# Transformer block: modulation, long convolution, differential attention, product-key experts

A Trainium2 kernel in raw Bass, and a series of changes to it. Each change is traced through the code, then its result is given.

The kernel runs one transformer block as a sequence of stages, and each stage is an `nc.Block()` with one program per engine over a shared SBUF `arena`. The sync engine streams weights, the tensor engine multiplies into the four banks of `psA` under `a_full` and `a_free`, and `psB` serves most of the other products. The projection stage also sums the modulation products in `acc`, writes them as rows of `mod_rows` in HBM, and the output stage later broadcasts those rows. The last stage picks 16 experts per head with `choose`, gathers their rows into 16 slots and adds them up on the vector engine. Semaphores order the work between the engines, and on the vector engine `Chain.link` makes each linked step wait for its own increment.

## The inputs

The reference program's inputs, by name, type and shape:

~~~text
x: float32 [1, 256, 2048]
c: float32 [1, 2048]
ctx: float32 [1, 256, 2048]
c_ctx: float32 [2048]
w_mod: float32 [1, 2048, 12288]
b_mod: float32 [1, 12288]
norm_pre_mix: float32 [1, 2048]
norm_post_mix: float32 [1, 2048]
norm_pre_ffn: float32 [1, 2048]
norm_post_ffn: float32 [1, 2048]
w_in: float32 [1, 2048, 10240]
hy_conv_w: float32 [1, 3, 3072]
hy_conv_b: float32 [1, 3072]
filt_w1: float32 [1, 33, 64]
filt_b1: float32 [1, 64]
filt_w2: float32 [1, 64, 64]
filt_b2: float32 [1, 64]
filt_w3: float32 [1, 64, 64]
filt_b3: float32 [1, 64]
filt_w_out: float32 [1, 64, 2048]
filt_freq: float32 [1, 64]
hy_bias: float32 [1, 1024]
da_lambda: float32 [1, 4, 64]
da_subln: float32 [1, 128]
w_hy_out: float32 [1, 1024, 2048]
w_da_out: float32 [1, 1024, 2048]
w_o: float32 [1, 2048, 2048]
peer_w_q: float32 [1, 2048, 2048]
peer_keys: float32 [1, 2, 8, 128, 128]
peer_u: float32 [1, 16384, 2048]
peer_v: float32 [1, 16384, 2048]
~~~

## The kernel

This version passes the check below. Parts that the changes do not touch are left out, as marked.

~~~python
from contextlib import ExitStack
import math
import numpy as np
import concourse.bass as bass
from concourse import mybir
F32 = mybir.dt.float32
U32 = mybir.dt.uint32
I32 = mybir.dt.int32
ALU = mybir.AluOpType
ACT = mybir.ActivationFunctionType
AX = mybir.AxisListType
P = 128
ARENA_KB = 204
D = 2048
SEQ = 256
CTX = 256
TT = SEQ // P
KD = D // P
C = D // 2
KC = C // P
GRID_W = 64
EPS = 1e-6
HEADS = 8
HD = 64
KV = CTX + SEQ
Q_OFF = 3 * C
K_OFF = Q_OFF + C
V_OFF = K_OFF + C
GATE_OFF = V_OFF + C
IN_COLS = GATE_OFF + 2 * D
N_MOD = 6
LAM_INIT = 0.8 - 0.6 * math.exp(0.0)
FILT_EMB = 33
FILT_ORDER = 64
PEER_HEADS = 8
N_KEYS = 128
N_EXPERTS = N_KEYS * N_KEYS
TOPK = 16
DK_HALF = 128
HP = 2 * PEER_HEADS
N = 512
KH = 8
RING = 4
SLOTS = 16
LOWEST = -3.0e38
TWO_PI_HI = 6.28125
TWO_PI_LO = 2.0 * math.pi - 6.28125
ROUND = 1.5 * 2.0 ** 23
MODULATE_END = 2 * (2 * D // N)
PROJECT_END = MODULATE_END + 2 * (2 * C // N) + 2 * (4 * C // N)
ATTEND_END = PROJECT_END + 2 * (2 * D // N)
BRANCH_END = ATTEND_END + 2 * (D // N)
OUT_END = BRANCH_END + 2 * (D // N)
ALL_END = OUT_END + 2 * (D // N)
V_C, V_CCTX, V_NORM, V_BSH, V_BSC = 0, 16, 32, 48, 64
def constants():
# ... lines 57 to 71 left out
    inv = 10000.0 ** (-np.arange(half, dtype=f64) / half)
    row = np.repeat(np.arange(SEQ // GRID_W), GRID_W)[:, None] * inv
    col = np.tile(np.arange(GRID_W), SEQ // GRID_W)[:, None] * inv
    cos = np.concatenate([np.cos(row), np.cos(row), np.cos(col), np.cos(col)], axis=1)
    sin = np.concatenate([-np.sin(row), np.sin(row), -np.sin(col), np.sin(col)], axis=1)
    f = lambda a: np.ascontiguousarray(a, dtype=np.float32)
    return {
# ... lines 79 to 82 left out
        "k_iota": f(np.tile(np.arange(TOPK), (P, 1))),
# ... lines 84 to 86 left out
    def full(name, col, banks):
        halves.append((name, 0, col, True, False, banks))
        halves.append((name, KH * P, col, False, True, banks))
# ... lines 90 to 104 left out
def uses(halves):
    bank, partial, found = 0, 0, []
    for _, _, _, _, ends, banks in halves:
        if ends:
            found.append((bank, 1, bank + banks))
            bank += banks
        else:
            partial += 1
            found.append((bank, 0, partial))
    return found
class Chain:
    def __init__(self, eng, sem, base=0):
        self.eng, self.sem, self.base, self.n = eng, sem, base, 0
    def link(self, ins, then=None):
        ins.then_inc(self.sem, 1)
        self.n += 1
        self.eng.wait_ge(self.sem, self.base + self.n)
        if then is not None:
            self.eng.sem_inc(then, 1)
def rsqrt(nc, ch, x, y, tmp):
    ch.link(nc.vector.tensor_scalar(tmp.bitcast(I32), x.bitcast(I32), 1, None, ALU.logical_shift_right))
    ch.link(nc.vector.tensor_scalar(y.bitcast(I32), tmp.bitcast(I32), -1.0, 1597463007.0, ALU.mult, ALU.add))
    for _ in range(4):
        ch.link(nc.vector.tensor_tensor(tmp, x, y, ALU.mult))
        ch.link(nc.vector.tensor_tensor(tmp, tmp, y, ALU.mult))
        ch.link(nc.vector.tensor_scalar(tmp, tmp, -0.5, 1.5, ALU.mult, ALU.add))
        ch.link(nc.vector.tensor_tensor(y, y, tmp, ALU.mult))
def build(nc, io, out):
    with ExitStack() as whole:
        def sem(name):
            return whole.enter_context(nc.semaphore(name))
        def scratch(name, shape):
            return nc.dram_tensor(name, shape, F32).ap()
        mod_rows = scratch("mod_rows", (4, D))
        filt_spec = scratch("filt_spec", (P, 4, C))
        shifted = scratch("shifted", (SEQ + 2, 3 * C))
        psA = whole.enter_context(nc.psum_tensor("psA", [P, 4, N], F32))
        psB = whole.enter_context(nc.psum_tensor("psB", [P, 4, N], F32))
        arena = whole.enter_context(nc.sbuf_tensor("arena", [P, ARENA_KB * 256], F32))
        ident = whole.enter_context(nc.sbuf_tensor("ident", [P, P], F32))
        ones = whole.enter_context(nc.sbuf_tensor("ones", [P, 1], F32))
        cols = whole.enter_context(nc.sbuf_tensor("cols", [P, 80], F32))
        small = whole.enter_context(nc.sbuf_tensor("small", [P, 8 + 4 * HD], F32))
# ... lines 148 to 198 left out
        with ExitStack() as st:
# ... lines 200 to 228 left out
            def _(sp):
                sp.dma_start(vecs[V_C:V_C + 16, :], io["c"].rearrange("a (k p) -> (a k) p", p=P)).then_inc(s_vec, 16)
                sp.dma_start(vecs[V_CCTX:V_CCTX + 16, :], io["c_ctx"].rearrange("(k p) -> k p", p=P)).then_inc(s_vec, 16)
                sp.dma_start(vecs[V_NORM:V_NORM + 16, :], io["norm_pre_mix"].rearrange("a (k p) -> (a k) p", p=P)).then_inc(s_vec, 16)
                sp.dma_start(vecs[V_BSH:V_BSH + 32, :],
                             io["b_mod"][:, 0:2 * D].rearrange("a (k p) -> (a k) p", p=P)).then_inc(s_vec, 16)
                sp.dma_start(ident[:], io["k_ident"]).then_inc(s_con, 16)
                stream(sp, 0, 2)
                for i in range(4):
                    sp.dma_start(xin[:, i, :], x_rows[i]).then_inc(s_x[i], 16)
                stream(sp, 2, 4)
                stream(sp, 4, MODULATE_END + RING)
# ... lines 241 to 273 left out
            def _(pool):
                nc.gpsimd.memset(ones[:], 1.0).then_inc(s_ones, 1)
                for t in range(TT):
                    if t:
                        pool.wait_ge(s_hf, 4)
                    pool.dma_start(window[:, 0, :], io["k_window"][t * P:(t + 1) * P, :]).then_inc(s_win, 16)
                    pool.dma_start(window[:, 1, :], io["k_window_b"][t * P:(t + 1) * P, :]).then_inc(s_win, 16)
# ... lines 281 to 334 left out
            def _(v):
# ... lines 336 to 338 left out
                def sine_argument(layer):
# ... lines 340 to 346 left out
                    ch.link(nc.vector.scalar_tensor_tensor(arg[:, 0, :], arg[:, 1, :], -TWO_PI_LO, arg[:, 0, :], ALU.mult, ALU.add))
                    nc.vector.tensor_scalar(arg[:, 0, :], arg[:, 0, :], 3.1415925, -3.1415925, ALU.min, ALU.max).then_inc(s_fa, 1)
                sine_argument(0)
                for i in range(4):
# ... lines 351 to 354 left out
                    rsqrt(nc, ch, rstd[:, i:i + 1], rtmp[:, 0:1], rtmp[:, 1:2])
                    nc.vector.tensor_scalar(xin[:, i, :], xin[:, i, :], rtmp[:, 0:1], None, ALU.mult).then_inc(s_norm, 1)
                    if i < 2:
                        sine_argument(i + 1)
# ... lines 359 to 380 left out
                v.wait_ge(s_xe, 16)
                for r, dst in ((0, uT), (1, uctxT)):
                    for k in range(KD):
                        nc.vector.tensor_scalar(dst[:, k, :], dst[:, k, :], gain[:, r, k:k + 1], shift[:, r, k:k + 1],
                                                ALU.mult, ALU.add).then_inc(s_mod, 1)
        with ExitStack() as st:
# ... lines 387 to 392 left out
            z_tmp = at(176, TT, N)
            wm = at(180, 2, 2, C)
            acc = at(196, 2, C)
            rope = at(180, 2, TT, HD)
            H_CHUNKS = 3 * C // N
            KV_CHUNKS = 2 * C // N
            VECS = 4
            s_wm = [sem("s_wm0"), sem("s_wm1")]
            s_wmu, s_acc, s_mrow, s_mcopy = sem("s_wmu"), sem("s_acc"), sem("s_mrow"), sem("s_mcopy")
            s_mout, s_mfree = sem("s_mout"), sem("s_mfree")
            s_zero, s_zout, s_pout, s_shift, s_taps, s_conv = (sem("s_zero"), sem("s_zout"), sem("s_pout"),
                                                               sem("s_shift"), sem("s_taps"), sem("s_conv"))
            s_rope, s_v2, s_v2m = sem("s_rope"), sem("s_v2"), sem("s_v2m")
            block = st.enter_context(nc.Block())
            first_bank = place[MODULATE_END][0]
            kv_bank = first_bank
            hy_bank = kv_bank + KV_CHUNKS * 2 * TT
            q_bank = hy_bank + H_CHUNKS * TT
            @block.sync
            def _(sp):
                n = MODULATE_END + RING
                for i in range(8 * VECS * 2):
                    vec, half, kp = i // 16, (i // 8) % 2, i % 8
                    if i >= 2:
                        sp.wait_ge(s_wmu, i - 1)
                    col = (2 + vec) * D + half * C
                    sp.dma_start(wm[:, i % 2, :, :],
                                 io["w_mod"][0, 2 * kp * P:2 * (kp + 1) * P, col:col + C].rearrange("(k p) n -> p k n", p=P)
                                 ).then_inc(s_wm[i % 2], 16)
                    if i % 8 == 7:
                        stream(sp, n, n + 1)
                        n += 1
                stream(sp, n, PROJECT_END + RING)
            @block.scalar
            def _(act):
                act.sem_inc(s_mfree, 2)
                def evacuate(bank, dst):
                    act.wait_ge(a_full, bank + 1)
                    return nc.scalar.activation(dst, psA[:, bank % 4, :], ACT.Copy).then_inc(a_free, 1)
                def mod_row_out(i):
                    act.wait_ge(s_mrow, i + 1)
                    nc.scalar.activation(acc[0:1, i % 2, :], psB[0:1, 2 * (i % 2):2 * (i % 2) + 2, :].rearrange("p a n -> p (a n)"),
                                         ACT.Copy).then_inc(s_mcopy, 1)
                    act.wait_ge(s_mcopy, i + 1)
                    act.dma_start(mod_rows[i // 2:i // 2 + 1, (i % 2) * C:(i % 2 + 1) * C], acc[0:1, i % 2, :]).then_inc(s_mout, 16)
                    act.wait_ge(s_mout, 16 * (i + 1))
                    act.sem_inc(s_mfree, 1)
                for j in range(KV_CHUNKS):
                    dst = (k_all, v_all)[j // 2]
                    for i in range(2 * TT):
                        evacuate(kv_bank + 2 * TT * j + i, dst[:, i, (j % 2) * N:(j % 2 + 1) * N])
                    if j:
                        mod_row_out(2 * j - 2)
                        mod_row_out(2 * j - 1)
                for j in range(H_CHUNKS):
                    if j:
                        act.wait_ge(s_conv, j)
                        act.wait_ge(s_pout, 16 * j)
                    for t in range(TT):
                        evacuate(hy_bank + TT * j + t, p_in[:, t, :])
                    if j == 0:
                        mod_row_out(2 * KV_CHUNKS - 2)
                        mod_row_out(2 * KV_CHUNKS - 1)
                for j in range(C // N):
                    for t in range(TT):
                        evacuate(q_bank + TT * j + t, q_lat[:, t, j * N:(j + 1) * N])
            @block.gpsimd
            def _(pool):
                nc.gpsimd.memset(z_tmp[0:3, :, :], 0.0).then_inc(s_zero, 1)
                pool.wait_ge(s_zero, 1)
                zeros = z_tmp[0:3, :, :].rearrange("p t n -> p (t n)")
                pool.dma_start(shifted[0, :].rearrange("(a n) -> a n", n=C), zeros).then_inc(s_zout, 16)
                pool.dma_start(shifted[SEQ + 1, :].rearrange("(a n) -> a n", n=C), zeros).then_inc(s_zout, 16)
                pool.wait_ge(s_zout, 32)
                for j in range(H_CHUNKS):
                    cs = slice(j * N, (j + 1) * N)
                    if j:
                        pool.wait_ge(s_conv, j)
                    pool.dma_start(taps, io["hy_conv_w"][0, :, cs].partition_broadcast(P)).then_inc(s_taps, 16)
                    pool.dma_start(tap_bias, io["hy_conv_b"][0, cs].partition_broadcast(P)).then_inc(s_taps, 16)
                    pool.wait_ge(a_free, hy_bank + TT * (j + 1))
                    pool.dma_start(shifted[1:SEQ + 1, cs].rearrange("(t p) n -> p t n", p=P), p_in).then_inc(s_pout, 16)
                    pool.wait_ge(s_pout, 16 * (j + 1))
                    pool.dma_start(p_prev, shifted[0:SEQ, cs].rearrange("(t p) n -> p t n", p=P)).then_inc(s_shift, 16)
                    pool.dma_start(p_next, shifted[2:SEQ + 2, cs].rearrange("(t p) n -> p t n", p=P)).then_inc(s_shift, 16)
                    if j == 0:
                        pool.wait_ge(s_acc, 2 * VECS)
                        pool.dma_start(rope[:, 0, :, :], io["k_rope_cos"].rearrange("(t p) d -> p t d", p=P)).then_inc(s_rope, 16)
                        pool.dma_start(rope[:, 1, :, :], io["k_rope_sin"].rearrange("(t p) d -> p t d", p=P)).then_inc(s_rope, 16)
            @block.tensor
            def _(pe):
                def token_tile(src, t, half):
                    return lambda k: src[:, half * KH + k, t * P:(t + 1) * P]
                def mod_sum(i):
                    pe.wait_ge(s_acc, i + 1)
                    if i >= 2:
                        pe.wait_ge(s_mcopy, i - 1)
                    for q in range(2):
                        last = nc.tensor.matmul(psB[0:1, 2 * (i % 2) + q, :], ones[:], acc[:, i % 2, q * N:(q + 1) * N],
                                                start=True, stop=True)
                    last.then_inc(s_mrow, 1)
                n = MODULATE_END
                for j in range(KV_CHUNKS):
                    for half in range(2):
                        gemm_half(pe, n, [token_tile(uT, t, half) for t in range(TT)]
                                  + [token_tile(uctxT, t, half) for t in range(TT)])
                        n += 1
                    if j:
                        mod_sum(2 * j - 2)
                        mod_sum(2 * j - 1)
                for j in range(H_CHUNKS + C // N):
                    for half in range(2):
                        gemm_half(pe, n, [token_tile(uT, t, half) for t in range(TT)])
                        n += 1
                    if j == 0:
                        mod_sum(2 * KV_CHUNKS - 2)
                        mod_sum(2 * KV_CHUNKS - 1)
            @block.vector
            def _(v):
                MOD_LINKS = KD
                with v.Fori(0, VECS) as vec:
                    for half in range(2):
                        ch = Chain(v, s_v2m, (2 * vec + half) * MOD_LINKS)
                        for kp in range(8):
                            v.wait_ge(s_wm[kp % 2], (vec * 8 + half * 4 + kp // 2 + 1) * 16)
                            if kp == 0:
                                v.wait_ge(s_mfree, 2 * vec + half + 1)
                            for j in range(2):
                                k = 2 * kp + j
                                if k == 0:
                                    ins = nc.vector.tensor_scalar(acc[:, half, :], wm[:, 0, 0, :], cols[:, 0:1], None, ALU.mult)
                                else:
                                    ins = nc.vector.scalar_tensor_tensor(acc[:, half, :], wm[:, kp % 2, j, :], cols[:, k:k + 1],
                                                                         acc[:, half, :], ALU.mult, ALU.add)
                                ch.link(ins)
                            v.sem_inc(s_wmu, 1)
                        assert ch.n == MOD_LINKS
                        v.sem_inc(s_acc, 1)
                ch = Chain(v, s_v2)
                def rotate(x, t):
# ... lines 533 to 543 left out
                def over_tiles(w):
                    return w.unsqueeze(1).broadcast_to((P, TT, N))
                for j in range(H_CHUNKS):
# ... lines 547 to 559 left out
                    else:
                        ch.link(nc.vector.tensor_tensor(hy_x0[:, :, cs], z_tmp, bias, ALU.add))
                    v.sem_inc(s_conv, 1)
                    if j == 2:
                        v.wait_ge(s_rope, 32)
# ... lines 565 to 570 left out
        with ExitStack() as st:
# ... lines 572 to 586 left out
            def _(act):
                act.dma_start(dft[:, 0, :, :], io["k_cos"].rearrange("(t p) f -> p t f", p=P)).then_inc(s_spec, 16)
                act.dma_start(dft[:, 1, :, :], io["k_sin"].rearrange("(t p) f -> p t f", p=P)).then_inc(s_spec, 16)
                act.dma_start(spec, filt_spec).then_inc(s_spec, 16)
                act.dma_start(idft[:, 0, :, :], io["k_icos"].rearrange("(t p) f -> p t f", p=P)).then_inc(s_spec, 16)
                act.dma_start(idft[:, 1, :, :], io["k_isin"].rearrange("(t p) f -> p t f", p=P)).then_inc(s_spec, 16)
                act.dma_start(small[:, 8:8 + 4 * HD], io["da_lambda"][0].rearrange("a d -> (a d)").partition_broadcast(P)).then_inc(s_lam, 16)
                for h in range(HEADS):
                    act.wait_ge(s_kt, 2 * h + 1)
                    nc.scalar.activation(kT[:, h, :], psA[:, (2 * h) % 4, :], ACT.Copy).then_inc(s_kte, 1)
                    act.wait_ge(s_kt, 2 * h + 2)
                    nc.scalar.activation(qT[:, h, :], psA[:, (2 * h + 1) % 4, 0:SEQ], ACT.Copy).then_inc(s_kte, 1)
                for n in range(2 * TT):
                    act.wait_ge(s_yt, n + 1)
                    t, kq = n // 2, n % 2
                    nc.scalar.activation(y_hyT[:, 4 * kq:4 * kq + 4, t * P:(t + 1) * P],
                                         psA[:, n, :].rearrange("p (k t) -> p k t", k=4), ACT.Copy).then_inc(s_yt_e, 1)
                act.wait_ge(s_lsum, 1)
                nc.scalar.activation(lam_exp, lam_sum, ACT.Exp).then_inc(s_lexp, 1)
# ... lines 606 to 646 left out
            def _(v):
                ch = Chain(v, s_v3)
                for nh, ps in ((0, psA), (1, psB)):
                    v.wait_ge(s_uf, 2)
                    cs = slice(nh * N, (nh + 1) * N)
                    for f in range(TT):
                        re, im, k_re, k_im = ps[:, f, :], ps[:, 2 + f, :], spec[:, f, cs], spec[:, 2 + f, cs]
                        ch.link(nc.vector.tensor_tensor(tmp[:, 0, :], re, k_re, ALU.mult))
                        ch.link(nc.vector.tensor_tensor(tmp[:, 1, :], im, k_im, ALU.mult))
                        ch.link(nc.vector.tensor_tensor(y_re[:, f, cs], tmp[:, 0, :], tmp[:, 1, :], ALU.add))
                        ch.link(nc.vector.tensor_tensor(tmp[:, 0, :], re, k_im, ALU.mult))
                        ch.link(nc.vector.tensor_tensor(tmp[:, 1, :], im, k_re, ALU.mult))
                        ch.link(nc.vector.tensor_tensor(y_im[:, f, cs], tmp[:, 0, :], tmp[:, 1, :], ALU.subtract))
                    v.sem_inc(s_prod, 1)
                v.wait_ge(s_lam, 16)
                for i in range(2):
                    ch.link(nc.vector.tensor_tensor_reduce(tmp[:, 0, 0:HD], lam_in[:, 2 * i, :], lam_in[:, 2 * i + 1, :],
                                                           1.0, 0.0, ALU.mult, ALU.add, lam_sum[:, i:i + 1]))
                v.sem_inc(s_lsum, 1)
                for t in range(TT):
                    for nh in range(2):
                        v.wait_ge(s_inv, 2 * t + nh + 1)
                        cs = slice(nh * N, (nh + 1) * N)
                        nc.vector.tensor_tensor(hy_x0[:, t, cs], psB[:, 2 * t + nh, :], hy_x0[:, t, cs], ALU.mult).then_inc(s_y, 1)
                v.wait_ge(s_lexp, 1)
                ch.link(nc.vector.tensor_tensor(neg_lam, lam_exp[:, 1:2], lam_exp[:, 0:1], ALU.subtract))
                ch.link(nc.vector.tensor_scalar(neg_lam, neg_lam, -LAM_INIT, None, ALU.add))
        o_all = at(168, TT, C)
        with ExitStack() as st:
# ... lines 676 to 688 left out
            SCALE = HD ** -0.5
            @block.sync
            def _(sp):
                sp.dma_start(subln, io["da_subln"][0].partition_broadcast(P)).then_inc(s_sub, 16)
                stream(sp, PROJECT_END + RING, ATTEND_END + RING)
            @block.scalar
            def _(act):
                for h in range(HEADS):
                    for i in range(4):
                        act.wait_ge(s_max, 4 * h + i + 1)
                        nc.scalar.activation(probs[:, h % 2, i, :], psB[:, i, :], ACT.Exp, scale=SCALE,
                                             bias=stat[:, h % 2, 0, i:i + 1],
                                             accum_out=stat[:, h % 2, 1, i:i + 1]).then_inc(s_exp, 1)
                    for t in range(TT):
                        act.wait_ge(s_at, TT * h + t + 1)
                        nc.scalar.activation(aT[:, h % 2, :, t * P:(t + 1) * P],
                                             psB[:, t, :].rearrange("p (k t) -> p k t", k=4), ACT.Copy).then_inc(s_ate, 1)
                    for t in range(TT):
                        act.wait_ge(a_full, gate_bank + TT * h + t + 1)
                        nc.scalar.activation(gates[:, t, h * N:(h + 1) * N], psA[:, (gate_bank + TT * h + t) % 4, :],
                                             ACT.Tanh, scale=0.5).then_inc(a_free, 1)
            @block.tensor
            def _(pe):
                for h in range(HEADS):
                    if h:
                        pe.wait_ge(s_o, TT * h)
                    for i in range(4):
                        comp, t = i // TT, i % TT
                        d0 = comp * HD
                        nc.tensor.matmul(psB[:, i, :], qT[d0:d0 + HD, h, t * P:(t + 1) * P], kT[d0:d0 + HD, h, :],
                                         start=True, stop=True).then_inc(s_sc, 1)
                    n = PROJECT_END + 2 * h
                    gemm_half(pe, n, [lambda k, t=t: uT[:, k, t * P:(t + 1) * P] for t in range(TT)])
                    for t in range(TT):
                        pe.wait_ge(s_diff, TT * h + t + 1)
                        for b in range(4):
                            last = nc.tensor.transpose(psB[:, t, b * P:(b + 1) * P], probs[:, h % 2, t, b * P:(b + 1) * P], ident[:])
                        last.then_inc(s_at, 1)
                    gemm_half(pe, n + 1, [lambda k, t=t: uT[:, KH + k, t * P:(t + 1) * P] for t in range(TT)])
                    for t in range(TT):
                        pe.wait_ge(s_ate, TT * h + t + 1)
                        for b in range(4):
                            last = nc.tensor.matmul(psB[:, 2 + t, 0:P], aT[:, h % 2, b, t * P:(t + 1) * P],
                                                    v_all[:, b, h * P:(h + 1) * P], start=(b == 0), stop=(b == 3))
                        last.then_inc(s_pv, 1)
            @block.vector
            def _(v):
                ch = Chain(v, s_v4)
                for h in range(HEADS):
                    st_ = stat[:, h % 2, :, :]
                    for i in range(4):
                        v.wait_ge(s_sc, 4 * h + i + 1)
                        ch.link(nc.vector.tensor_reduce(st_[:, 0, i:i + 1], psB[:, i, :], AX.X, ALU.max))
                        nc.vector.tensor_scalar(st_[:, 0, i:i + 1], st_[:, 0, i:i + 1], -SCALE, None, ALU.mult).then_inc(s_max, 1)
                    v.wait_ge(s_exp, 4 * h + 4)
                    ch.link(nc.vector.reciprocal(st_[:, 2, :], st_[:, 1, :]))
                    ch.link(nc.vector.tensor_scalar(st_[:, 2, TT:4], st_[:, 2, TT:4], neg_lam, None, ALU.mult))
                    for t in range(TT):
                        one, two = probs[:, h % 2, t, :], probs[:, h % 2, TT + t, :]
                        ch.link(nc.vector.tensor_scalar(one, one, st_[:, 2, t:t + 1], None, ALU.mult))
                        nc.vector.scalar_tensor_tensor(one, two, st_[:, 2, TT + t:TT + t + 1], one, ALU.mult, ALU.add).then_inc(s_diff, 1)
                    for t in range(TT):
                        v.wait_ge(s_pv, TT * h + t + 1)
                        o = o_all[:, t, h * P:(h + 1) * P]
                        nc.vector.tensor_copy(o, psB[:, 2 + t, 0:P]).then_inc(s_o, 1)
                        v.wait_ge(s_o, TT * h + t + 1)
                        ch.link(nc.vector.tensor_tensor_reduce(junk, o, o, 1.0, 0.0, ALU.mult, ALU.add,
                                                               squares[:, t * HEADS + h:t * HEADS + h + 1]))
                ch.link(nc.vector.tensor_scalar(squares, squares, 1.0 / P, EPS, ALU.mult, ALU.add))
                rsqrt(nc, ch, squares, o_rstd, r_tmp)
                v.wait_ge(s_sub, 16)
                ch.link(nc.vector.tensor_scalar(subln, subln, 1.0 - LAM_INIT, None, ALU.mult))
                heads = o_all.rearrange("p t (h d) -> p (t h) d", d=P)
                ch.link(nc.vector.tensor_tensor(heads, heads, o_rstd.unsqueeze(2).broadcast_to((P, 2 * HEADS, P)), ALU.mult))
                ch.link(nc.vector.tensor_tensor(heads, heads, subln.unsqueeze(1).broadcast_to((P, 2 * HEADS, P)), ALU.mult))
# ... lines 764 to 767 left out
        with ExitStack() as st:
# ... lines 769 to 780 left out
            keys = at(96, HP, DK_HALF)
            keysT = at(104, HP, N_KEYS)
            rs = small[:, 8:40]
            s_keys, s_kt4, s_kt4e, s_ydt, s_ydte, s_m, s_mt4, s_mte = (
                sem("s_keys"), sem("s_kt4"), sem("s_kt4e"), sem("s_ydt"), sem("s_ydte"), sem("s_m"), sem("s_mt4"), sem("s_mte"))
            s_row, s_rowd, s_xin, s_mix, s_h, s_ht, s_hte, s_q, s_qt, s_qte, s_s, s_se, s_v5 = (
                sem("s_row"), sem("s_rowd"), sem("s_xin"), sem("s_mix"), sem("s_h"), sem("s_ht"), sem("s_hte"), sem("s_q"),
                sem("s_qt"), sem("s_qte"), sem("s_s"), sem("s_se"), sem("s_v5"))
            block = st.enter_context(nc.Block())
            s_rdst = [sem(f"s_rdst{r}") for r in range(4)]
            m_bank = place[ATTEND_END][0]
            o_bank = place[BRANCH_END][0]
            pq_bank = place[OUT_END][0]
            CH = D // N
            ROWS = [(0, 2, "norm_post_mix", g1_row), (1, 3, None, shift_row), (2, 4, "norm_pre_ffn", gain_row),
                    (3, 5, "norm_post_ffn", g2_row)]
            @block.sync
            def _(sp):
                stream(sp, ATTEND_END + RING, ALL_END)
            @block.gpsimd
            def _(pool):
                used = 0
                for r, b, norm, dst in ROWS:
                    if r == 0:
                        pool.wait_ge(a_full, m_bank + 4 * CH - TT)
                    if r == 1:
                        pool.wait_ge(s_m, TT * CH)
                    pool.dma_start(dst, mod_rows[r].partition_broadcast(P)).then_inc(s_rdst[r], 16)
                    if used:
                        pool.wait_ge(s_rowd, used)
                    pool.dma_start(row_tmp, io["b_mod"][0, b * D:(b + 1) * D].partition_broadcast(P)).then_inc(s_row, 16)
                    used += 1
                    if norm:
                        pool.wait_ge(s_rowd, used)
                        pool.dma_start(row_tmp, io[norm][0].partition_broadcast(P)).then_inc(s_row, 16)
                        used += 1
            @block.scalar
            def _(act):
                def evacuate(bank, dst, **how):
                    act.wait_ge(a_full, bank + 1)
                    return nc.scalar.activation(dst, psA[:, bank % 4, :], ACT.Copy, **how).then_inc(a_free, 1)
                for n in range(2 * TT):
                    act.wait_ge(s_ydt, n + 1)
# ... lines 824 to 864 left out
            def _(pe):
                def part(src, t, half=0):
                    return lambda k: src[:, half * KH + k, t * P:(t + 1) * P]
                def turn(src, t, c0, bank):
# ... lines 869 to 921 left out
                for j in range(CH):
                    for half in range(2):
                        gemm_half(pe, n, [part(hT, t, half) for t in range(TT)])
                        n += 1
                        if half == 0 and j:
                            score(j - 1)
                score(CH - 1)
            @block.vector
            def _(v):
                ch = Chain(v, s_v5)
                for j in range(CH):
                    cs = slice(j * N, (j + 1) * N)
                    for t in range(TT):
                        hy = m_bank + 4 * j + t
                        v.wait_ge(a_full, hy + 1)
                        ch.link(nc.vector.scalar_tensor_tensor(m[:, t, cs], gates[:, t, cs], 1.0, psA[:, hy % 4, :], ALU.add, ALU.mult))
                        v.sem_inc(a_free, 1)
                    for t in range(TT):
                        da = m_bank + 4 * j + TT + t
                        v.wait_ge(a_full, da + 1)
                        ch.link(nc.vector.scalar_tensor_tensor(da_part[:, t, :], gates[:, t, D + j * N:D + (j + 1) * N], 1.0,
                                                               psA[:, da % 4, :], ALU.add, ALU.mult))
                        v.sem_inc(a_free, 1)
                        nc.vector.tensor_tensor(m[:, t, cs], m[:, t, cs], da_part[:, t, :], ALU.add).then_inc(s_m, 1)
                loads = 0
                for r, b, norm, dst in ROWS:
                    loads += 1
                    v.wait_ge(s_rdst[r], 16)
                    v.wait_ge(s_row, 16 * loads)
                    ch.link(nc.vector.tensor_tensor(dst, dst, row_tmp, ALU.add))
                    v.sem_inc(s_rowd, 1)
                    if norm:
                        loads += 1
                        v.wait_ge(s_row, 16 * loads)
                        one = 1.0 if norm == "norm_pre_ffn" else 0.0
                        ch.link(nc.vector.scalar_tensor_tensor(dst, dst, one, row_tmp, ALU.add, ALU.mult))
                        v.sem_inc(s_rowd, 1)
                v.wait_ge(s_xin, 16 * TT)
                for t in range(TT):
# ... lines 961 to 972 left out
        with ExitStack() as st:
            slots = at(0, SLOTS, D)
            total = at(176, D)
            s_key = at(192, 2, 2, N_KEYS)
            cand = at(194, N_KEYS * 2)
            hot = at(195, TOPK, TOPK)
            iota = at(196, TOPK)
            top_v = at(196.25, 2, TOPK)
            top_vu = at(196.5, 2, TOPK).bitcast(U32)
            top_vf = at(196.75, 2, TOPK)
            best = at(197, 2, TOPK)
            best_u = at(197.25, TOPK).bitcast(U32)
            ab_u = at(197.5, 2, TOPK).bitcast(U32)
            ab = at(197.75, 2, TOPK)
            pick = at(198, 2, TOPK)
            rows = at(198.25, 2, TOPK).bitcast(U32)
            neg_max = at(198.5, 2)
            e_sum = at(198.75, 2, 2)
            e_g = at(199, 2, TOPK)
            dots = at(199.25, 2, TOPK)
            act_ = at(199.5, 2, TOPK)
            wgt = at(199.75, 2, TOPK)
            rs = at(200, 4)
            s_iota = sem("s_iota")
            s_row_idx, s_gathers = sem("s_row_idx"), sem("s_gathers")
            s_slot = [sem(f"s_slot{i}") for i in range(SLOTS)]
            s_used, s_nmax, s_eg, s_dots, s_gelu, s_v6, s_top, s_vsum, s_out = (
                sem("s_used"), sem("s_nmax"), sem("s_eg"), sem("s_dots"), sem("s_gelu"), sem("s_v6"), sem("s_top"),
                sem("s_vsum"), sem("s_out"))
            s_done, s_step = sem("s_done"), sem("s_step")
            block = st.enter_context(nc.Block())
            u_tab, v_tab = io["peer_u"][0], io["peer_v"][0]
            PAIRS = PEER_HEADS // 2
            @block.gpsimd
            def _(pool):
                pool.dma_start(iota, io["k_iota"]).then_inc(s_iota, 16)
                pool.sem_inc(s_used, SLOTS)
                with pool.Fori(0, TT * PAIRS) as pair:
                    for par in range(2):
                        head = 2 * pair + par
                        pool.wait_ge(s_row_idx, head + 1)
                        pool.sem_inc(s_gathers, 1)
                        for table in (u_tab, v_tab):
                            for j in range(TOPK):
                                pool.wait_ge(s_used, head * 2 * TOPK + (TOPK if table is v_tab else 0) + j + 1)
                                pool.sem_inc(s_gathers, 1)
                                nc.gpsimd.indirect_dma_start(
                                    out=slots[:, j, :], out_offset=None, in_=table,
                                    in_offset=bass.IndirectOffsetOnAxis(ap=rows[:, par, j:j + 1], axis=0)).then_inc(s_slot[j], 16)
            @block.scalar
            def _(act):
                with act.Fori(0, TT * PAIRS) as pair:
                    for par in range(2):
                        head = 2 * pair + par
                        act.wait_ge(s_nmax, head + 1)
                        nc.scalar.activation(e_g[:, par, :], best[:, par, :], ACT.Exp, bias=neg_max[:, par:par + 1],
                                             accum_out=e_sum[:, par, 0:1]).then_inc(s_eg, 1)
                        act.wait_ge(s_dots, head + 1)
                        nc.scalar.activation(act_[:, par, :], dots[:, par, :], ACT.Gelu).then_inc(s_gelu, 1)
            @block.vector
            def _(v):
                TOP_LINKS = 27
                all_scores = scores.rearrange("p t b k -> p (t b) k")
                def top16(ch, values, out_v, out_i):
                    ch.link(nc.vector.max(out=out_v[:, 0:8], in_=values), s_step)
                    ch.link(nc.vector.max_index(out=out_i[:, 0:8], in_max=out_v[:, 0:8], in_values=values), s_step)
                    ch.link(nc.vector.match_replace(out=values, in_to_replace=out_v[:, 0:8], in_values=values, imm_value=LOWEST), s_step)
                    ch.link(nc.vector.max(out=out_v[:, 8:16], in_=values), s_step)
                    ch.link(nc.vector.max_index(out=out_i[:, 8:16], in_max=out_v[:, 8:16], in_values=values), s_step)
                def choose(head, par):
                    ch = Chain(v, s_top, head * TOP_LINKS)
                    ch.link(nc.vector.tensor_copy(s_key[:, par, :, :], all_scores[:, bass.ds(2 * head, 2), :]), s_step)
                    for i in range(2):
                        top16(ch, s_key[:, par, i, :], top_v[:, i, :], top_vu[:, i, :])
                    ch.link(nc.vector.tensor_copy(top_vf, top_vu))
                    a_side = top_v[:, 0, :].unsqueeze(2).broadcast_to((P, TOPK, TOPK))
                    b_side = top_v[:, 1, :].unsqueeze(1).broadcast_to((P, TOPK, TOPK))
                    ch.link(nc.vector.tensor_tensor(cand.rearrange("p (a b) -> p a b", b=TOPK), a_side, b_side, ALU.add), s_step)
                    top16(ch, cand, best[:, par, :], best_u)
                    nc.vector.tensor_scalar(neg_max[:, par:par + 1], best[:, par, 0:1], -1.0, None, ALU.mult).then_inc(s_nmax, 1)
                    ch.link(nc.vector.tensor_scalar(ab_u[:, 0, :], best_u, 4, None, ALU.logical_shift_right))
                    ch.link(nc.vector.tensor_scalar(ab_u[:, 1, :], best_u, TOPK - 1, None, ALU.bitwise_and))
                    ch.link(nc.vector.tensor_copy(ab, ab_u))
                    for i in range(2):
                        where = ab[:, i, :].unsqueeze(2).broadcast_to((P, TOPK, TOPK))
                        numbers = iota.unsqueeze(1).broadcast_to((P, TOPK, TOPK))
                        of_key = top_vf[:, i, :].unsqueeze(1).broadcast_to((P, TOPK, TOPK))
                        ch.link(nc.vector.tensor_tensor(hot, where, numbers, ALU.is_equal))
                        ch.link(nc.vector.tensor_tensor(hot, hot, of_key, ALU.mult))
                        ch.link(nc.vector.tensor_reduce(pick[:, i, :], hot, AX.X, ALU.add))
                    nc.vector.scalar_tensor_tensor(rows[:, par, :], pick[:, 0, :], float(N_KEYS), pick[:, 1, :],
                                                   ALU.mult, ALU.add).then_inc(s_row_idx, 1)
                    assert ch.n == TOP_LINKS, ch.n
                def multiply(head, t, par):
                    for j in range(TOPK):
                        v.wait_ge(s_slot[j], 32 * head + 16)
                        nc.vector.tensor_tensor_reduce(slots[:, j, :], slots[:, j, :], h[:, t, :], 1.0, 0.0, ALU.mult, ALU.add,
                                                       dots[:, par, j:j + 1]).then_inc(s_used, 1)
                    v.wait_ge(s_used, head * 2 * TOPK + TOPK + SLOTS)
                    v.sem_inc(s_dots, 1)
                def add_up(head, par):
                    v.wait_ge(s_eg, head + 1)
                    ch = Chain(v, s_v6, head * 3)
                    ch.link(nc.vector.reciprocal(e_sum[:, par, 1:2], e_sum[:, par, 0:1]))
                    ch.link(nc.vector.tensor_scalar(e_g[:, par, :], e_g[:, par, :], e_sum[:, par, 1:2], None, ALU.mult))
                    v.wait_ge(s_gelu, head + 1)
                    ch.link(nc.vector.tensor_tensor(wgt[:, par, :], e_g[:, par, :], act_[:, par, :], ALU.mult))
                    for j in range(TOPK):
                        v.wait_ge(s_slot[j], 32 * head + 32)
                        nc.vector.scalar_tensor_tensor(total, slots[:, j, :], wgt[:, par, j:j + 1], total, ALU.mult, ALU.add).then_inc(s_used, 1)
                        v.wait_ge(s_used, head * 2 * TOPK + TOPK + j + 1 + SLOTS)
                v.wait_ge(s_iota, 16)
                choose(0, 0)
                end = Chain(v, s_vsum)
                for t in range(TT):
                    end.link(nc.vector.memset(total, 0.0))
                    def two_heads(pair, last=False):
                        for par in range(2):
                            head = 2 * pair + par
                            multiply(head, t, par)
                            if not (last and par == 1):
                                choose(head + 1, 1 - par)
                            add_up(head, par)
                    first = t * PAIRS
# ... lines 1097 to 1116 left out
            def _(sp):
                for t in range(TT):
                    sp.wait_ge(s_done, t + 1)
                    sp.dma_start(out[0, t * P:(t + 1) * P, :], x1[:, t, :]).then_inc(s_out, 16)
                sp.wait_ge(s_out, 16 * TT)
_INS = ["x", "c", "ctx", "c_ctx", "w_mod", "b_mod", "norm_pre_mix", "norm_post_mix", "norm_pre_ffn", "norm_post_ffn",
# ... lines 1123 to 1125 left out
def kernel(**inputs):
# ... lines 1127 to 1132 left out
    for name, a in [(n, inputs[n]) for n in _INS] + list(constants().items()):
        a = _np.ascontiguousarray(a)
        arrays[f"in_{name}_dram"] = a
        io[name] = nc.dram_tensor(f"in_{name}_dram", a.shape, _mybir.dt.from_np(a.dtype), kind="ExternalInput").ap()
    out = nc.dram_tensor("out_0_dram", (1, SEQ, D), F32, kind="ExternalOutput").ap()
# ... lines 1138 to 1141 left out
~~~

## The check

Each version is built for the chip and then run in the instruction-level simulator with its race detector on. The run must end, and the outputs must be finite and agree with the reference within bounds. A version can fail by a data race (a PSUM bank conflict among them), a semaphore race, a deadlock, NaN or inf, wrong values, a read of memory that it has not written, or a refusal by the build. The simulator fills memory that was never written with NaN and refuses most reads of bytes that still belong to an earlier tile.

## Change 1, to the kernel above

~~~diff
--- before.py
+++ after.py
@@ -119,8 +119,6 @@
         ins.then_inc(self.sem, 1)
         self.n += 1
         self.eng.wait_ge(self.sem, self.base + self.n)
-        if then is not None:
-            self.eng.sem_inc(then, 1)
 def rsqrt(nc, ch, x, y, tmp):
     ch.link(nc.vector.tensor_scalar(tmp.bitcast(I32), x.bitcast(I32), 1, None, ALU.logical_shift_right))
     ch.link(nc.vector.tensor_scalar(y.bitcast(I32), tmp.bitcast(I32), -1.0, 1597463007.0, ALU.mult, ALU.add))
~~~

The change deletes from `Chain.link` the `sem_inc` of the semaphore passed as `then`, so the calls that pass `s_step` no longer increment it. Two things are to be checked: whether no engine waits for a value of `s_step`, and whether the waits on `s_top` alone order each write of `s_key`, `cand`, `top_v` and `best` before the instruction that reads it.

`s_step` is created in the last stage and reaches the engine as the `then` of `link`, 17 times per call of `choose`. In that stage the gpsimd program waits for `s_row_idx` and `s_used`, the scalar program for `s_nmax` and `s_dots`, the sync program for `s_done` and `s_out`. On the vector engine `choose` waits for `s_top`, and `multiply` and `add_up` for `s_slot`, `s_used`, `s_eg`, `s_gelu` and `s_v6`. The deleted lines raise none of these, so each wait keeps what it counts.

`link` still runs `ins.then_inc(self.sem, 1)` and then `self.eng.wait_ge(self.sem, self.base + self.n)`. The Trainium skill's page "PSUM — Partial Sum Buffer" states that an increment attached to an engine instruction fires on its completion. A call has 27 links, equal to `TOP_LINKS`, and starts from `head * 27`. `s_key` is written in steps 1, 4 and 9, `top_v` in steps 2, 5, 7 and 10, `cand` in steps 13 and 16, and `best` in steps 14 and 17. Each reader is issued behind its writer's wait, so it reads finished data.

Verdict: it passes the check.

Result: the version passed the check.

## Change 2, to the kernel above

~~~diff
--- before.py
+++ after.py
@@ -399,7 +399,7 @@
             VECS = 4
             s_wm = [sem("s_wm0"), sem("s_wm1")]
             s_wmu, s_acc, s_mrow, s_mcopy = sem("s_wmu"), sem("s_acc"), sem("s_mrow"), sem("s_mcopy")
-            s_mout, s_mfree = sem("s_mout"), sem("s_mfree")
+            s_mout = [sem("s_mout0"), sem("s_mout1")]
             s_zero, s_zout, s_pout, s_shift, s_taps, s_conv = (sem("s_zero"), sem("s_zout"), sem("s_pout"),
                                                                sem("s_shift"), sem("s_taps"), sem("s_conv"))
             s_rope, s_v2, s_v2m = sem("s_rope"), sem("s_v2"), sem("s_v2m")
@@ -425,7 +425,6 @@
                 stream(sp, n, PROJECT_END + RING)
             @block.scalar
             def _(act):
-                act.sem_inc(s_mfree, 2)
                 def evacuate(bank, dst):
                     act.wait_ge(a_full, bank + 1)
                     return nc.scalar.activation(dst, psA[:, bank % 4, :], ACT.Copy).then_inc(a_free, 1)
@@ -434,9 +433,7 @@
                     nc.scalar.activation(acc[0:1, i % 2, :], psB[0:1, 2 * (i % 2):2 * (i % 2) + 2, :].rearrange("p a n -> p (a n)"),
                                          ACT.Copy).then_inc(s_mcopy, 1)
                     act.wait_ge(s_mcopy, i + 1)
-                    act.dma_start(mod_rows[i // 2:i // 2 + 1, (i % 2) * C:(i % 2 + 1) * C], acc[0:1, i % 2, :]).then_inc(s_mout, 16)
-                    act.wait_ge(s_mout, 16 * (i + 1))
-                    act.sem_inc(s_mfree, 1)
+                    act.dma_start(mod_rows[i // 2:i // 2 + 1, (i % 2) * C:(i % 2 + 1) * C], acc[0:1, i % 2, :]).then_inc(s_mout[i % 2], 16)
                 for j in range(KV_CHUNKS):
                     dst = (k_all, v_all)[j // 2]
                     for i in range(2 * TT):
@@ -456,6 +453,8 @@
                 for j in range(C // N):
                     for t in range(TT):
                         evacuate(q_bank + TT * j + t, q_lat[:, t, j * N:(j + 1) * N])
+                for half in range(2):
+                    act.wait_ge(s_mout[half], 16 * VECS)
             @block.gpsimd
             def _(pool):
                 nc.gpsimd.memset(z_tmp[0:3, :, :], 0.0).then_inc(s_zero, 1)
@@ -516,7 +515,7 @@
                         for kp in range(8):
                             v.wait_ge(s_wm[kp % 2], (vec * 8 + half * 4 + kp // 2 + 1) * 16)
                             if kp == 0:
-                                v.wait_ge(s_mfree, 2 * vec + half + 1)
+                                v.wait_ge(s_mout[half], vec * 16)
                             for j in range(2):
                                 k = 2 * kp + j
                                 if k == 0:
~~~

The change replaces `s_mfree` and the single `s_mout` with one `s_mout` semaphore per half, waited on by the vector engine and at the scalar block's end. Two things are to be checked: whether `s_mout[half]` at `vec * 16` means every earlier reader of `acc[:, half, :]` has finished, and whether all rows of `mod_rows` have landed before the gpsimd queue reads them.

Pass `vec` of a half has index i = 2 * vec + half. The readers of `acc[:, half, :]` outside the vector engine are the two matmuls of `mod_sum(i)` and the row DMA. The Trainium skill's page "TensorE: Matmul & The Clock Gate" says matmuls complete in program order, so `s_mrow` on the last covers both. The scalar engine waits for `s_mrow`, copies, waits for `s_mcopy`, then issues the DMA that adds 16 to `s_mout[i % 2]`. The vector engine waits for 0, 16, 32 and 48. The DMA of pass `vec` follows `s_acc`, raised behind that wait, so only `vec` DMAs can have been issued and `vec * 16` is their full total. Every earlier reader is finished.

Calls 0 to 5 of `mod_row_out` stand in the K/V loop and 6 and 7 at `j == 0` of the next loop: four per half, 64 = `16 * VECS`. After both closing waits the scalar engine issues the attention copies that raise `s_ate`. The tensor engine waits for those before the banks from `m_bank` on, and gpsimd's first load waits for `a_full` at `m_bank + 4 * CH - TT`. All rows have landed by then.

Verdict: it passes the check.

Result: the version passed the check.

## Change 3, on top of change 2

~~~diff
--- before.py
+++ after.py
@@ -115,12 +115,10 @@
 class Chain:
     def __init__(self, eng, sem, base=0):
         self.eng, self.sem, self.base, self.n = eng, sem, base, 0
-    def link(self, ins, then=None):
+    def link(self, ins):
         ins.then_inc(self.sem, 1)
         self.n += 1
         self.eng.wait_ge(self.sem, self.base + self.n)
-        if then is not None:
-            self.eng.sem_inc(then, 1)
 def rsqrt(nc, ch, x, y, tmp):
     ch.link(nc.vector.tensor_scalar(tmp.bitcast(I32), x.bitcast(I32), 1, None, ALU.logical_shift_right))
     ch.link(nc.vector.tensor_scalar(y.bitcast(I32), tmp.bitcast(I32), -1.0, 1597463007.0, ALU.mult, ALU.add))
@@ -786,7 +784,6 @@
                 sem("s_row"), sem("s_rowd"), sem("s_xin"), sem("s_mix"), sem("s_h"), sem("s_ht"), sem("s_hte"), sem("s_q"),
                 sem("s_qt"), sem("s_qte"), sem("s_s"), sem("s_se"), sem("s_v5"))
             block = st.enter_context(nc.Block())
-            s_rdst = [sem(f"s_rdst{r}") for r in range(4)]
             m_bank = place[ATTEND_END][0]
             o_bank = place[BRANCH_END][0]
             pq_bank = place[OUT_END][0]
@@ -804,7 +801,7 @@
                         pool.wait_ge(a_full, m_bank + 4 * CH - TT)
                     if r == 1:
                         pool.wait_ge(s_m, TT * CH)
-                    pool.dma_start(dst, mod_rows[r].partition_broadcast(P)).then_inc(s_rdst[r], 16)
+                    pool.dma_start(dst, mod_rows[r].partition_broadcast(P)).then_inc(s_row, 16)
                     if used:
                         pool.wait_ge(s_rowd, used)
                     pool.dma_start(row_tmp, io["b_mod"][0, b * D:(b + 1) * D].partition_broadcast(P)).then_inc(s_row, 16)
@@ -944,8 +941,7 @@
                         nc.vector.tensor_tensor(m[:, t, cs], m[:, t, cs], da_part[:, t, :], ALU.add).then_inc(s_m, 1)
                 loads = 0
                 for r, b, norm, dst in ROWS:
-                    loads += 1
-                    v.wait_ge(s_rdst[r], 16)
+                    loads += 2
                     v.wait_ge(s_row, 16 * loads)
                     ch.link(nc.vector.tensor_tensor(dst, dst, row_tmp, ALU.add))
                     v.sem_inc(s_rowd, 1)
@@ -998,7 +994,7 @@
             s_used, s_nmax, s_eg, s_dots, s_gelu, s_v6, s_top, s_vsum, s_out = (
                 sem("s_used"), sem("s_nmax"), sem("s_eg"), sem("s_dots"), sem("s_gelu"), sem("s_v6"), sem("s_top"),
                 sem("s_vsum"), sem("s_out"))
-            s_done, s_step = sem("s_done"), sem("s_step")
+            s_done = sem("s_done")
             block = st.enter_context(nc.Block())
             u_tab, v_tab = io["peer_u"][0], io["peer_v"][0]
             PAIRS = PEER_HEADS // 2
@@ -1033,20 +1029,20 @@
                 TOP_LINKS = 27
                 all_scores = scores.rearrange("p t b k -> p (t b) k")
                 def top16(ch, values, out_v, out_i):
-                    ch.link(nc.vector.max(out=out_v[:, 0:8], in_=values), s_step)
-                    ch.link(nc.vector.max_index(out=out_i[:, 0:8], in_max=out_v[:, 0:8], in_values=values), s_step)
-                    ch.link(nc.vector.match_replace(out=values, in_to_replace=out_v[:, 0:8], in_values=values, imm_value=LOWEST), s_step)
-                    ch.link(nc.vector.max(out=out_v[:, 8:16], in_=values), s_step)
-                    ch.link(nc.vector.max_index(out=out_i[:, 8:16], in_max=out_v[:, 8:16], in_values=values), s_step)
+                    ch.link(nc.vector.max(out=out_v[:, 0:8], in_=values))
+                    ch.link(nc.vector.max_index(out=out_i[:, 0:8], in_max=out_v[:, 0:8], in_values=values))
+                    ch.link(nc.vector.match_replace(out=values, in_to_replace=out_v[:, 0:8], in_values=values, imm_value=LOWEST))
+                    ch.link(nc.vector.max(out=out_v[:, 8:16], in_=values))
+                    ch.link(nc.vector.max_index(out=out_i[:, 8:16], in_max=out_v[:, 8:16], in_values=values))
                 def choose(head, par):
                     ch = Chain(v, s_top, head * TOP_LINKS)
-                    ch.link(nc.vector.tensor_copy(s_key[:, par, :, :], all_scores[:, bass.ds(2 * head, 2), :]), s_step)
+                    ch.link(nc.vector.tensor_copy(s_key[:, par, :, :], all_scores[:, bass.ds(2 * head, 2), :]))
                     for i in range(2):
                         top16(ch, s_key[:, par, i, :], top_v[:, i, :], top_vu[:, i, :])
                     ch.link(nc.vector.tensor_copy(top_vf, top_vu))
                     a_side = top_v[:, 0, :].unsqueeze(2).broadcast_to((P, TOPK, TOPK))
                     b_side = top_v[:, 1, :].unsqueeze(1).broadcast_to((P, TOPK, TOPK))
-                    ch.link(nc.vector.tensor_tensor(cand.rearrange("p (a b) -> p a b", b=TOPK), a_side, b_side, ALU.add), s_step)
+                    ch.link(nc.vector.tensor_tensor(cand.rearrange("p (a b) -> p a b", b=TOPK), a_side, b_side, ALU.add))
                     top16(ch, cand, best[:, par, :], best_u)
                     nc.vector.tensor_scalar(neg_max[:, par:par + 1], best[:, par, 0:1], -1.0, None, ALU.mult).then_inc(s_nmax, 1)
                     ch.link(nc.vector.tensor_scalar(ab_u[:, 0, :], best_u, 4, None, ALU.logical_shift_right))
~~~

The change removes `s_step` and the `then` argument, and moves the `mod_rows` loads from `s_rdst` onto `s_row`, which the `row_tmp` loads also increment. Two things are to be checked: whether the chain on `s_top` alone orders the steps of `choose`, and whether `s_row` can reach `16 * loads` only once the loads that the vector engine is about to read have landed.

`link` still attaches one `s_top` increment to each instruction and waits for `self.base + self.n` before the next is issued. The 27 links of a call start from `head * TOP_LINKS`, so the `s_key` copy, the `top16` steps and the `cand` addition each complete before their reader. The first place holds.

`s_row` now takes 16 from every load. For r = 0 gpsimd issues the `g1_row` load (total 16) and the `b_mod` load (32), waits for `s_rowd` at 1, and issues the `norm_post_mix` load into `row_tmp` (48). For r = 1 it waits for `s_m` at 8, raised by vector instructions ahead of the `ROWS` loop, and issues the `shift_row` load (64). `pool.wait_ge(s_rowd, used)` stands only behind that load.

Two loads are therefore in flight with `s_row` at 32, while the vector engine, `loads` at 3, waits for 48. The Trainium skill's page "DMA: Bandwidth & Descriptors" states that a later DMA's increments can fill an earlier one's count on a shared semaphore. The `shift_row` load can meet the wait alone, and the `scalar_tensor_tensor` then reads a `row_tmp` whose norm row has not landed.

Verdict: it fails with a semaphore race.

Result: the version failed with a semaphore race.

~~~text
SemaphoreRace: DVE (I-4291) waits for semaphore $182 s_row >= 48, which can be met by Pool (I-3431) (incremented it to 48) and also by Pool (I-3433) (incremented it to 64): on hardware the wait may pass after either.
~~~

## Change 4, on top of change 2

~~~diff
--- before.py
+++ after.py
@@ -453,8 +453,6 @@
                 for j in range(C // N):
                     for t in range(TT):
                         evacuate(q_bank + TT * j + t, q_lat[:, t, j * N:(j + 1) * N])
-                for half in range(2):
-                    act.wait_ge(s_mout[half], 16 * VECS)
             @block.gpsimd
             def _(pool):
                 nc.gpsimd.memset(z_tmp[0:3, :, :], 0.0).then_inc(s_zero, 1)
~~~

The change removes the scalar engine's two closing waits on `s_mout[half]`, which stood after the last `q_lat` evacuation. Two things are to be checked: whether the last DMA of each half has finished reading `acc` before a later stage writes those bytes, and whether the last rows of `mod_rows` are ordered before the gpsimd loads that broadcast them.

Four DMAs per half each add 16 to `s_mout[half]`, so both semaphores end at 64. The wait that stays is `v.wait_ge(s_mout[half], vec * 16)`, for 0, 16, 32 and 48; 48 covers the DMAs of i = 0 to 5. The last two, i = 6 and i = 7, read `acc[0:1, half, :]`. `acc` fills 196 to 204 KB of the arena, where the last stage puts `iota` at 196 and `rs` at 200. Their issue on the scalar queue is not their completion.

i // 2 is 3 for both, so they write the two halves of `mod_rows[3]`, which gpsimd broadcasts into `g2_row`. Its waits there, on `a_full`, `s_m` and `s_rowd`, are raised by the tensor and vector engines, which know `s_mout[half]` only up to 48.

The steps from 48 to 64 on `s_mout0` and `s_mout1` have no engine ordered after them, and the program can end with them outstanding. That is a semaphore race. It needs no overlapping access, only the unawaited increments.

Verdict: it fails with a semaphore race.

Result: the version failed with a semaphore race.

~~~text
SemaphoreRace: The program ends on core 0 but no engine of the core is ordered after these semaphore increments. Wait for each on core 0 before the program ends (a plain Pool drain also waits for Pool's own DMAs):
  semaphore $139 s_mout0: Activation (I-1050) (incremented it to 64)
  semaphore $140 s_mout1: Activation (I-1054) (incremented it to 64)
~~~
